# A change to a kernel

A Trainium2 kernel in Tile. Each change is traced through the code before it is run; then its result is given, and at the end why.

## The inputs

From the reference program:

~~~python
D_MODEL = 1024
BATCH = 1
SEQ = 1024
DEPTH = 1
ML_HEADS = 4
ML_DIM = 64
ML_WIDTH = ML_HEADS * ML_DIM
ML_CHUNK = 64
CONV_W = 4
DA_HEADS = 4
DA_QK_DIM = 32
DA_V_DIM = 2 * DA_QK_DIM
DA_WIDTH = DA_HEADS * DA_V_DIM
NSA_HEADS = 8
NSA_GROUPS = 2
NSA_REP = NSA_HEADS // NSA_GROUPS
NSA_DIM = 64
NSA_WIDTH = NSA_HEADS * NSA_DIM
NSA_KV = NSA_GROUPS * NSA_DIM
CMP_BLOCK = 32
CMP_STRIDE = 16
CMP_HIDDEN = 4 * NSA_DIM
SEL_BLOCK = 64
SEL_TOPK = 16
WINDOW = 512
Q_BLOCK = 128
D_MIX = ML_WIDTH + DA_WIDTH + NSA_WIDTH
D_FF = 4 * D_MODEL
EPS = 1e-6
FORCE_SCORE = 1e4
IN_SIZES = (ML_WIDTH, ML_WIDTH, ML_WIDTH, ML_WIDTH, ML_HEADS, ML_HEADS,
            2 * DA_HEADS * DA_QK_DIM, 2 * DA_HEADS * DA_QK_DIM, DA_WIDTH,
            NSA_WIDTH, NSA_KV, NSA_KV, NSA_KV, NSA_KV, NSA_KV, NSA_KV, 3 * NSA_HEADS)
IN_COLS = sum(IN_SIZES)
kernel_name = 'hybrid_mlstm_diffattn_nsa_block'
F32 = jnp.float32
_drawn_inputs = setup_inputs
def setup_inputs(seed: int = 0) -> dict:
    key = jax.random.key(seed)
    ks = jax.random.split(key, 18)
    def nrm(k, shape, scale):
        return jax.random.normal(k, shape, F32) * scale
    x = nrm(ks[0], (BATCH, SEQ, D_MODEL), 1.0)
    norm1 = 1.0 + nrm(ks[1], (DEPTH, D_MODEL), 0.02)
    w_in = nrm(ks[2], (DEPTH, D_MODEL, IN_COLS), D_MODEL ** -0.5)
    ml_conv = nrm(ks[3], (DEPTH, CONV_W, 2 * ML_WIDTH), CONV_W ** -0.5)
    ig_bias = nrm(ks[4], (DEPTH, ML_HEADS), 0.1)
    fg_bias = jnp.linspace(3.0, 6.0, ML_HEADS, dtype=F32)[None, :] + nrm(ks[5], (DEPTH, ML_HEADS), 0.01)
    ml_gate_bias = jnp.concatenate([ig_bias, fg_bias], axis=-1)
    ml_norm = 1.0 + nrm(ks[6], (DEPTH, ML_WIDTH), 0.02)
    da_lambda = nrm(ks[7], (DEPTH, 4, DA_QK_DIM), 0.1)
    da_norm = 1.0 + nrm(ks[8], (DEPTH, DA_WIDTH), 0.02)
    nsa_pe = nrm(ks[9], (DEPTH, 2, CMP_BLOCK, NSA_DIM), 0.1)
    nsa_w1 = nrm(ks[10], (DEPTH, 2, CMP_BLOCK * NSA_DIM, CMP_HIDDEN), (CMP_BLOCK * NSA_DIM) ** -0.5)
    nsa_w2 = nrm(ks[11], (DEPTH, 2, CMP_HIDDEN, NSA_DIM), CMP_HIDDEN ** -0.5)
    w_out = nrm(ks[12], (DEPTH, D_MIX, D_MODEL), D_MIX ** -0.5)
    norm2 = 1.0 + nrm(ks[13], (DEPTH, D_MODEL), 0.02)
    w_ff1 = nrm(ks[14], (DEPTH, D_MODEL, D_FF), D_MODEL ** -0.5)
    w_ff2 = nrm(ks[15], (DEPTH, D_FF, D_MODEL), D_FF ** -0.5)
    final_norm = 1.0 + nrm(ks[16], (D_MODEL,), 0.02)
    return {'x': x, 'norm1': norm1, 'w_in': w_in, 'ml_conv': ml_conv, 'ml_gate_bias': ml_gate_bias,
            'ml_norm': ml_norm, 'da_lambda': da_lambda, 'da_norm': da_norm, 'nsa_pe': nsa_pe,
            'nsa_w1': nsa_w1, 'nsa_w2': nsa_w2, 'w_out': w_out, 'norm2': norm2,
            'w_ff1': w_ff1, 'w_ff2': w_ff2, 'final_norm': final_norm}
def setup_inputs(seed=0):
    import zlib
    import numpy as np
    out = dict(_drawn_inputs(seed))
    spreads = {}
    factors = {'ml_norm': 83.631,
     'da_norm': 110.864,
     'nsa_pe': 38.638,
     'norm2': 12.252,
     'final_norm': 23.56,
     'nsa_w1': 3.465,
     'nsa_w2': 2.956}
    for name, (base, spread) in spreads.items():
        noise = np.random.default_rng([zlib.crc32(name.encode()), seed]).standard_normal(out[name].shape)
        drawn = base * np.exp(spread * noise) if base else spread * noise
        out[name] = jnp.asarray(drawn.astype(out[name].dtype))
    for name, factor in factors.items():
        out[name] = (out[name] * factor).astype(out[name].dtype)
    return out
~~~

## The kernel

This version passes the check below. Parts that the changes do not touch are left out, as marked.

~~~python
import math
from contextlib import ExitStack
import concourse.bass as bass
import concourse.tile as tile
from concourse import mybir
from concourse._compat import with_exitstack
F32 = mybir.dt.float32
F32R = mybir.dt.float32r
BF16 = mybir.dt.bfloat16
AF = mybir.ActivationFunctionType
ALU = mybir.AluOpType
AX = mybir.AxisListType
PSUM = bass.MemoryType.PSUM
P = 128
S = 1024
D = 1024
NT = S // P
KT = D // P
# ... lines 19 to 21 left out
LAM_INIT = 0.8 - 0.6 * math.exp(-0.3 * 0)
C_MLQ, C_MLK, C_MLV, C_MLO, C_MLI = 0, 256, 512, 768, 1024
C_DAQ, C_DAK, C_DAV = 1032, 1288, 1544
C_NSQ, C_KC, C_VC, C_KS, C_VS, C_KW, C_VW, C_NSG = 1800, 2312, 2440, 2568, 2696, 2824, 2952, 3080
# ... lines 26 to 49 left out
):
# ... lines 51 to 53 left out
    w_in_r = w_in[0].rearrange("(kt p) c -> p kt c", p=P)
    w_out_r = w_out[0].rearrange("(kt p) c -> p kt c", p=P)
    w1_r = w_ff1[0].rearrange("(kt p) c -> p kt c", p=P)
    w2_r = w_ff2[0].rearrange("(kt p) c -> p kt c", p=P)
    def rows_bc(src, n, off=0):
# ... lines 59 to 65 stand in the diff
    da_d = dr.tile([2, 2, 2, P, S], F32, name="da_d")
    nq_d = dr.tile([2, 4, P, S], F32, name="nq_d")
    UW = 1056
    def unit(name, shape=(P, 1024), dt=F32):
        v = up.tile([P, UW], dt, tag="u", name=name)[:, 0:math.prod(shape[1:])]
        return v.rearrange("p (a b) -> p a b", a=shape[1]) if len(shape) == 3 else v
    groups = {}
    turns = {}
    def bank(name, shape=(P, 512), tag="d"):
# ... lines 75 to 77 left out
        return mm.tile(list(shape), F32, tag=f"p{i}", name=name, bufs=1)
# ... lines 79 to 82 left out
    def merge(*streams):
        done = [0.0] * len(streams)
        pos = [0] * len(streams)
        total = [sum(c for c, _ in st) / w for st, w in streams]
        while True:
            live = [i for i, (st, _) in enumerate(streams) if pos[i] < len(st)]
            if not live:
                return
            i = min(live, key=lambda z: done[z] / max(total[z], 1e-9))
            c, fn = streams[i][0][pos[i]]
            pos[i] += 1
            done[i] += c
            fn()
    def merged(*streams):
        res = []
        def rec(c, fn):
            return c, (lambda: res.append((c, fn)))
        merge(*[([rec(c, fn) for c, fn in st], w) for st, w in streams])
        return res
    def small(name, n, dt=F32, p=P, bufs=None):
        return sm.tile([p, n], dt, tag=name, name=name, bufs=bufs)
    def hi_lo(src, hi, lo, scale=1.0):
        nc.scalar.activation(hi, src, AF.Copy, scale=scale)
# ... lines 106 to 109 left out
    ident = const.tile([P, P], F32, name="ident")
# ... lines 111 to 117 left out
    def rstd_of(name, ss, n, width):
        v = small(name + "_v", n)
        nc.vector.tensor_scalar(v, ss, 1.0 / width, EPS, op0=ALU.mult, op1=ALU.add)
        r = small(name + "_r", n)
        nc.gpsimd.tensor_tensor(r, v, mhalf[:, :n], op=ALU.pow)
        return r
    def norm_pre(name, xt, g_bc, t):
        junk = unit(f"{name}_j{t}")
        ss = small("n_ss", 1)
# ... lines 127 to 130 left out
    def norm_post(name, xs, dst_hi, dst_lo, t):
        h, tt = t // 4, t % 4
        for z in range(2):
            pt = bank(f"{name}_pt{t}_{z}", (P, 4, P))
            for k in range(4):
                kt = 4 * z + k
                nc.tensor.transpose(pt[:, k, :], xs[:, kt * P:(kt + 1) * P], ident)
            for u in range(2):
                hi = dst_hi[h][2 * z + u][:, :, tt * P:(tt + 1) * P]
                lo = dst_lo[h][2 * z + u][:, :, tt * P:(tt + 1) * P]
# ... lines 141 to 152 left out
    nc.sync.dma_start(g1, rows_bc(norm1, D))
    def T_mov(tiles, kt, h):
        return tiles[h][kt // 2][:, kt % 2, :]
    def T_stat(tiles, kt, t):
        tt = t % 4
        return tiles[t // 4][kt // 2][:, kt % 2, tt * P:(tt + 1) * P]
    NA = 264
    o_sb = [unit(f"o{i}", (P, 4, 256)) for i in range(2)]
# ... lines 161 to 173 stand in the diff
        def load():
            st["raw"] = [unit(f"{name}_raw{q}", (P, 4, NA)) for q in range(2)]
            for q in range(2):
                o = 0
                for c0, c in cols:
                    nc.sync.dma_start(st["raw"][q][:, :, o:o + c], w_in_r[:, 4 * q:4 * q + 4, c0:c0 + c])
                    o += c
        def split():
            st["w"] = [], []
            for q in range(2):
                wh = unit(f"{name}_hi{q}", (P, 4, NA), F32R)
                wl = unit(f"{name}_lo{q}", (P, 4, NA), F32R)
                hi_lo(st["raw"][q][:, :, 0:n], wh[:, :, 0:n], wl[:, :, 0:n])
                if g0 is not None:
                    hi_lo(wg[:, 4 * q:4 * q + 4, g0:g0 + 8], wh[:, :, n:n + 8], wl[:, :, n:n + 8])
                st["w"][0].append(wh)
                st["w"][1].append(wl)
        def tok(t):
            wh, wl = st["w"]
            pt = bank(f"{name}_p{t}")
            i = 0
            for kt in range(KT):
                for a, b in ((hTh, wh), (hTl, wh), (hTh, wl)):
                    nc.tensor.matmul(pt[:, :NA], T_stat(a, kt, t), b[kt // 4][:, kt % 4, :], start=(i == 0), stop=(i == 23))
                    i += 1
            evac(t, pt)
        return [(0.1, load), (0.1, split)] + [(2.7, lambda t=t: tok(t)) for t in range(NT)]
# ... lines 201 to 206 left out
    def evC(t, pt):
# ... lines 208 to 211 left out
    def evD(t, pt):
# ... lines 213 to 224 left out
    pB = proj_tok("pB", [(C_MLV, 256)], 0, evB)
# ... lines 226 to 229 left out
    for t in range(NT):
# ... lines 231 to 234 left out
        if t + 2 < NT:
            xs.append(norm_pre("n1", xts[t + 2], g1, t + 2))
        if t == 5:
            pB[0][1]()
        if t == 7:
            pB[1][1]()
        pA[2 + t]()
# ... lines 242 to 252 stand in the diff
            wh, wl = st["w"]
            pt = bank(f"{name}_p{h}")
            i = 0
            for kt in range(KT):
                for a, b in ((wh, hTh), (wl, hTh), (wh, hTl)):
                    nc.tensor.matmul(pt, a[:, kt, :], T_mov(b, kt, h), start=(i == 0), stop=(i == 23))
                    i += 1
            evac(h, pt)
        return [(0.1, load), (0.1, split), (5.2, lambda: half(0)), (5.2, lambda: half(1))]
    def run(tasks):
        for _, fn in tasks:
            fn()
    def ahead(groups, done=0):
        res = []
        for i, g in enumerate(groups):
            if i == 0:
                res += g[done:2]
                if len(groups) > 1:
                    res.append(groups[1][0])
            body = list(g[2:])
            nxt = []
            if i + 1 < len(groups):
                nxt.append((max(1, len(body) // 2) - 1, groups[i + 1][1]))
            if i + 2 < len(groups):
                nxt.append((max(1, len(body) // 2) - 1, groups[i + 2][0]))
            for z, tsk in enumerate(body):
                res += [f for at, f in nxt if at == z]
                res.append(tsk)
        return res
    cw = const.tile([P, 4, 4], F32, name="cw")
    with nc.allow_non_contiguous_dma("conv weights"):
        for j in range(4):
# ... lines 285 to 292 stand in the diff
            cv = unit(f"mlqk{j}")
            nc.vector.tensor_scalar(cv, zp, cw[:, j, 3:4], None, op0=ALU.mult)
            for d in range(1, 4):
                nc.vector.scalar_tensor_tensor(cv[:, d:S], zp[:, 0:S - d], cw[:, j, 3 - d:4 - d], cv[:, d:S],
                                               op0=ALU.mult, op1=ALU.add)
            nc.scalar.activation(cv, cv, AF.Silu)
            mlqk.append(cv)
        return proj_T(f"pml{j}", C_MLQ + P * j, ev)
    gmix = const.tile([P, 512], F32, name="gmix")
# ... lines 302 to 315 stand in the diff
                            pattern=[[1, P]], channel_multiplier=-1)
    NR = NT * 4
    identr = mlp.tile([NR, NR], F32R, name="identr", bufs=1)
    nc.vector.tensor_copy(identr, ident[0:NR, 0:NR])
    par = mlp.tile([NR, 2, 64], F32, name="par", bufs=1)
    nc.vector.tensor_reduce(par[:, :, 0:1], ident[0:NR, 0:NR].rearrange("p (n a) -> p a n", a=2), axis=AX.X, op=ALU.add)
    nc.vector.tensor_copy(par[:, :, 1:64], par[:, :, 0:1].to_broadcast([NR, 2, 63]))
    msk = mlp.tile([NR, 2 * NT], F32, name="msk", bufs=1)
    nc.vector.tensor_reduce(msk, ident[0:NR, 0:NR].rearrange("p (n a) -> p n a", a=2), axis=AX.X, op=ALU.add)
    def mrow(name, n=P, p=NR, dt=F32):
        return mlp.tile([p, n], dt, name=name, bufs=1)
# ... lines 327 to 369 left out
        p1 = bank("mlp1", tag="pre")
# ... lines 371 to 387 left out
    def pre_cols():
        pcol = bank("mlcol", tag="pre")
        for i, rows in enumerate((er, uT, bT)):
            nc.tensor.transpose(pcol[:, i * NR:(i + 1) * NR], rows, ident[0:NR, 0:NR])
        nc.vector.tensor_copy(cols.rearrange("p a c h -> p (a c h)"), pcol[:, 0:3 * NR])
        nc.vector.tensor_scalar(cols[:, 1], cols[:, 1], 0.125, None, op0=ALU.mult)
# ... lines 394 to 401 stand in the diff
    def ml_a(c):
        ck = slice(c * P, (c + 1) * P)
        pa = [bank(f"mla{c}_{a}", (P, 4, P), "ma") for a in range(2)]
        for h in range(4):
            nc.tensor.matmul(pa[h % 2][:, 2 + h // 2, :], identr[:, 4 * c + h:4 * c + h + 1].to_broadcast([NR, P]), cm,
# ... lines 407 to 428 left out
    def ml_b(c):
# ... lines 430 to 463 left out
        den = small("mlden", 4)
        nc.vector.scalar_tensor_tensor(den, num[:, :, 64], -1.0, num[:, :, 64], op0=ALU.mult, op1=ALU.max)
        nc.vector.tensor_tensor(den, den, cols[:, 2, c, :], op=ALU.max)
        nc.vector.reciprocal(den, den)
        y = mlp.tile([P, 256], F32, tag="y", name=f"mly{c}", bufs=2)
        nc.vector.tensor_tensor(y.rearrange("p (h d) -> p h d", h=4), num[:, :, 0:64],
# ... lines 470 to 476 stand in the diff
        if c + 1 < NT:
            ml_tasks.append((2.0, lambda c=c: ml_a(c + 1)))
        ml_tasks.append((2.2, lambda c=c: ml_b(c)))
    def proj_staged(nm, c0, dst, scale):
        d = {}
        def ev(h, pt):
            if h == 0:
                d["h"], d["l"] = unit(nm + "_sh", dt=F32R), unit(nm + "_sl", dt=F32R)
            hs = slice(512 * h, 512 * h + 512)
            hi_lo(pt, d["h"][:, hs], d["l"][:, hs], scale)
            if h == 1:
                nc.sync.dma_start(dst(0), f32(d["h"]))
                nc.sync.dma_start(dst(1), f32(d["l"]))
        return proj_T(nm, c0, ev)
    KH, KL = {}, {}
    def proj_keys(br, c0):
        bi = "sw".index(br)
        def ev(h, pt):
            if h == 0:
# ... lines 496 to 502 stand in the diff
                o = slice(64 - 64 * g, 128 - 64 * g)
                nc.scalar.copy(KH[br, g][r, hs], pt[r, :])
                nc.scalar.copy(KH[br, g][o, hs], pt[r, :])
                nc.vector.tensor_tensor(KL[br, g][0:64, hs], pt[r, :], f32(KH[br, g][r, hs]), op=ALU.subtract)
        return proj_T("k" + br, c0, ev)
    raws = {}
    def proj_cmp(nm, c0):
        def ev(h, pt):
            if h == 0:
                raws[nm] = [unit(f"{nm}T{g}") for g in range(2)]
            for g in range(2):
                dst = raws[nm][g]
                r = slice(64 * g, 64 * g + 64)
                eng = nc.scalar.copy if g == 0 else nc.vector.tensor_copy
                eng(dst[0:64, 512 * h:512 * h + 512], pt[r, :])
                if h == 0:
                    eng(dst[64:128, 0:511], pt[r, 1:512])
                else:
# ... lines 521 to 527 stand in the diff
    vcs = const.tile([P, 2, 2, 64], F32, name="vcs")
    def cmp_setup():
        nc.sync.dma_start(w2c, nsa_w2[0].rearrange("v (k p) d -> p v k d", p=P))
        pe_raw = unit("pe_raw")[0:32, 0:P]
        nc.sync.dma_start(pe_raw, nsa_pe[0].rearrange("v (a b) d -> (v a) (b d)", b=2))
        pe_ps = bank("pe_ps", tag="pre")
        nc.tensor.transpose(pe_ps[:, 0:32], pe_raw, ident[0:32, 0:32])
        nc.vector.tensor_copy(pe2.rearrange("p a b -> p (a b)"), pe_ps[:, 0:32])
        nc.gpsimd.memset(vcs, 0.0)
    def compress(v, nm):
        st = {}
        w1v = nsa_w1[0, v].rearrange("(a p) f -> p a f", p=P)
        def part(a4):
            if a4 == 0:
                st["pb"] = bank(f"cmp{nm}", tag="pre")
                st["w"] = []
                for i in range(2):
                    st["w"].append(unit(f"w1{nm}{i}", (P, 4, 256)))
                    nc.sync.dma_start(st["w"][i], w1v[:, 4 * i:4 * i + 4, :])
            elif a4 < 3:
                st["w"].append(unit(f"w1{nm}{a4 + 1}", (P, 4, 256)))
                nc.sync.dma_start(st["w"][a4 + 1], w1v[:, 4 * a4 + 4:4 * a4 + 8, :])
            pb, w1t = st["pb"], st["w"][a4]
            for aa in range(4):
                a = 4 * a4 + aa
                blk = small("blk", 2 * NCB)
                for g in range(2):
                    src = raws[nm][g].rearrange("p (c s) -> p c s", s=16)
                    o = (2 * a) // 16
                    nc.vector.tensor_scalar(blk[:, g * NCB:(g + 1) * NCB], src[:, o:o + NCB, (2 * a) % 16],
                                            pe2[:, v, a:a + 1], None, op0=ALU.add)
                nc.tensor.matmul(pb[0:2 * NCB, 0:256], blk, w1t[:, aa, :], start=(a == 0), stop=(a == 15))
        def fin():
            pb = st["pb"]
            gl_ = unit(f"gelu{nm}")
            hid, hb, g_t = (gl_[0:2 * NCB, 256 * i:256 * i + 256] for i in range(3))
# ... lines 564 to 576 left out
            po = bank(f"cmpo{nm}", tag="pre")
# ... lines 578 to 589 left out
            else:
                for g in range(2):
                    for m in range(2):
                        nc.tensor.matmul(po[0:NCB, g * 64:(g + 1) * 64],
                                         hid[:, m * 2 * NCB + g * NCB:m * 2 * NCB + (g + 1) * NCB],
                                         w2c[:, 1, m, :], start=(m == 0), stop=(m == 1))
                for r in range(2):
                    nc.vector.tensor_scalar(vcs[64 * r:64 * r + NCB, r].rearrange("p g d -> p (g d)"),
# ... lines 598 to 617 stand in the diff
    mlstk.close()
    mdiag = const.tile([P, P], BF16, name="mdiag")
    nc.gpsimd.memset(mdiag, 0.0)
    nc.gpsimd.affine_select(out=mdiag, in_=mdiag, compare_op=ALU.is_ge, fill=NEG, base=0,
                            pattern=[[-1, P]], channel_multiplier=1)
    mtail = const.tile([P, P], BF16, name="mtail")
    nc.gpsimd.memset(mtail, 0.0)
    nc.gpsimd.affine_select(out=mtail, in_=mtail, compare_op=ALU.is_gt, fill=NEG, base=0,
                            pattern=[[1, P]], channel_multiplier=-1)
    mcmp = const.tile([P, NT, 64], BF16, name="mcmp")
    nc.gpsimd.memset(mcmp, 0.0)
    nc.gpsimd.affine_select(out=mcmp, in_=mcmp, compare_op=ALU.is_ge, fill=NEG, base=-31,
# ... lines 630 to 645 stand in the diff
        lam_s = small("lam_s", 2, bufs=1)
        nc.vector.tensor_reduce(lam_s, lp, axis=AX.X, op=ALU.add)
        nc.scalar.activation(lam_s, lam_s, AF.Exp)
        nc.vector.tensor_tensor(nlam, lam_s[:, 1:2], lam_s[:, 0:1], op=ALU.subtract)
        nc.vector.tensor_scalar(nlam, nlam, -LAM_INIT, None, op0=ALU.add)
    dk = {}
    def da_keys(j):
        for jj in range(4):
            K = unit(f"dK{j}{jj}", dt=F32R)
            for b in range(2):
                src = da_d[1, j, b, 32 * jj:32 * jj + 32, :]
                nc.sync.dma_start(f32(K[64 * b:64 * b + 64]), bass.AP(tensor=src.tensor, offset=src.offset,
# ... lines 658 to 664 stand in the diff
                                                                 ap=[[S, 32], [32 * S, 4], [1, P]]))
        st["Q"] = Q
    def da_score(j, qt, hh, st):
        kl = P * (qt + 1)
        if hh == 0:
            st["rden"] = small("da_rden", 2, bufs=4)
# ... lines 671 to 673 left out
        for m in range(2):
            mp_ = 4 * j + 2 * hh + m
            Q, K = st["Q"][:, 2 * hh + m, :], dk[mp_]
            nm = small("da_nm", 2, bufs=8)
            s_ = []
            for z, n0 in enumerate(range(0, kl, 512)):
                n1 = min(n0 + 512, kl)
                b = bank(f"das{mp_}_{qt}_{z}", tag="ds")
                nc.tensor.matmul(b[:, 0:n1 - n0], Q, K[:, n0:n1], start=True, stop=(n1 < kl))
                if n1 == kl:
                    nc.tensor.matmul(b[:, n1 - n0 - P:n1 - n0], identb, mdiag, start=False, stop=True)
                nc.vector.tensor_reduce(nm[:, z:z + 1], b[:, 0:n1 - n0], axis=AX.X, op=ALU.max, negate=True)
# ... lines 686 to 692 stand in the diff
            ps_.append(p_)
        if kl > 512:
            nc.vector.tensor_tensor(dens[:, 0:2], dens[:, 0:2], dens[:, 2:4], op=ALU.add)
        rden = st["rden"]
        nc.vector.reciprocal(rden[:, hh:hh + 1], dens[:, 0:1])
        cf = small("da_cf", 1, bufs=4)
# ... lines 699 to 702 left out
        st["att"].append(ps_[0])
    def da_pv(j, qt, k0, st):
        n = min(4, qt + 1 - k0)
        if k0 == 0:
            st["po"] = bank(f"dao{j}_{qt}", tag="po")
        aT = []
        for hh in range(2):
# ... lines 710 to 716 stand in the diff
            kt = k0 + k
            for hh in range(2):
                h = 2 * j + hh
                nc.tensor.matmul(st["po"][64 * hh:64 * hh + 64, 0:P], dav[kt // 4][:, kt % 4, h * 64:(h + 1) * 64],
# ... lines 721 to 738 stand in the diff
        prev = None
        for qt in range(NT):
            st = sts[qt]
            sc_t = [(0.12 * (qt + 1) + 0.2, lambda qt=qt, hh=hh, st=st: da_score(j, qt, hh, st)) for hh in range(2)]
            if qt + 1 < NT:
                sc_t.insert(0, (0.1, lambda qt=qt: da_query(j, qt + 1, sts[qt + 1])))
            tasks += sc_t if prev is None else merged((sc_t, 1.0), (prev, 1.0))
            prev = [(0.44 * min(4, qt + 1 - k0), lambda qt=qt, k0=k0, st=st: da_pv(j, qt, k0, st))
                    for k0 in range(0, qt + 1, 4)] + [(0.1, lambda qt=qt, st=st: da_fin(j, qt, st))]
        return tasks + prev
    set_banks(d=(0, 1), ds=(2, 3, 4, 5), dt=(6,), po=(7,))
# ... lines 750 to 759 stand in the diff
            src = nq_d[z, 0, :, qt * P:(qt + 1) * P]
            nc.sync.dma_start(f32(dst), bass.AP(tensor=src.tensor, offset=src.offset,
                                                ap=[[S, 64], [64 * S, 8], [1, P]]))
        st["QS"], st["M2"] = QS, M2
        st["nm"] = small("ns_nm", 16, bufs=3)
        st["nm2"] = small("ns_nm2", 16, bufs=3)
        st["cf"] = small("ns_cf", 24, bufs=4)
    def ns_cmp(qt):
        st = ns_st[qt]
# ... lines 769 to 773 left out
            nc.tensor.matmul(o, st["QS"][:, h, :], kcs_h[:, g, :], start=True, stop=False)
            nc.tensor.matmul(o, st["QS"][:, h, :], kcs_l[:, g, :], start=False, stop=False)
            nc.tensor.matmul(o, identb, mcmp[:, qt, :], start=False, stop=True)
# ... lines 777 to 783 stand in the diff
                                 accum_out=dn[:, h:h + 1])
        nc.vector.tensor_scalar(dn, dn, 1e-30, None, op0=ALU.max)
        nc.vector.reciprocal(dn, dn)
        nc.vector.tensor_tensor(dn, dn, gt[:, :, 0], op=ALU.mult)
        nc.vector.tensor_tensor(pc, pc, dn[:, :, None].to_broadcast([P, 8, 64]), op=ALU.mult)
# ... lines 789 to 795 stand in the diff
            nc.tensor.matmul(py[:, h * 64:(h + 1) * 64], pcT[:, h // 2, :], vcs[:, h % 2, h // 4, :],
                             start=True, stop=True)
        nc.scalar.copy(st["y"], py)
    def ns_range(br, qt):
        k0 = 0 if br == "s" else max(0, qt - 4)
        return k0, qt + 1 - k0
    def ns_max(qt):
        st = ns_st[qt]
        tasks = []
        for bi, br in enumerate(("s", "w")):
            k0, nk = ns_range(br, qt)
            kl = nk * P
            for pi, off in enumerate(range(0, kl, 512)):
                w = min(512, kl - off)
                nb = 512 // w
                def piece(h0, bi=bi, br=br, pi=pi, off=off, w=w, nb=nb, k0=k0, kl=kl):
# ... lines 812 to 823 left out
                    dst = (st["nm"] if pi == 0 else st["nm2"])[:, 8 * bi + h0:8 * bi + h0 + n]
                    nc.vector.tensor_reduce(dst, mx_[:, 0:n * w].rearrange("p (h k) -> p h k", h=n), axis=AX.X,
                                            op=ALU.max, negate=True)
                    if pi == 1 and h0 + n >= 8:
                        a = st["nm"][:, 8 * bi:8 * bi + 8]
                        nc.vector.tensor_tensor(a, a, st["nm2"][:, 8 * bi:8 * bi + 8], op=ALU.min)
                for h0 in range(0, 8, nb):
                    tasks.append((0.42 * w * min(nb, 8) / 1000.0 + 0.05, lambda h0=h0, f=piece: f(h0)))
        def rows():
            pt = bank(f"nsr{qt}", tag="ch")
            nc.tensor.transpose(pt[0:16, 0:P], st["nm"], ident)
            mr = small("ns_mr", P, F32R, 16, bufs=2)
            nc.vector.tensor_copy(mr, pt[0:16, 0:P])
            for bi in range(2):
                nc.sync.dma_start(f32(st["M2"][64 + bi:65 + bi, :, :]), f32(mr[8 * bi:8 * bi + 8, :]))
        tasks.append((0.15, rows))
        return [(0.05, lambda: ns_q(qt))] + tasks + [(3.5, lambda: ns_cmp(qt))]
    def ns_attn(qt):
        st = ns_st[qt]
        units = [(bi, br, k) for bi, br in enumerate(("s", "w")) for k in range(ns_range(br, qt)[1])]
        tasks = []
# ... lines 845 to 851 stand in the diff
                nc.tensor.matmul(s_, KL[br, g][0:66, ks], st["M2"][0:66, gs, :], start=True, stop=False)
                nc.tensor.matmul(s_, KH[br, g][:, ks], st["QS"][:, gs, :], start=False, stop=True)
                nc.scalar.activation(pT[:, g, :], s_, AF.Exp)
            pv = pT.rearrange("p g (r q) -> p (g r) q", r=4)
            if k == nk - 1:
                nc.gpsimd.affine_select(out=pv, in_=pv, compare_op=ALU.is_ge, fill=0.0, base=0,
# ... lines 858 to 862 left out
        def pv_(bi, br, k):
            k0, nk = ns_range(br, qt)
            kt = k0 + k
            pT = st["p", br, k]
            if k == 0:
                st["o", br] = bank(f"nso{br}{qt}", tag="ot")
            for g in (1, 0):
                c0 = P * bi + 64 * g
# ... lines 871 to 888 stand in the diff
            tasks.append((0.9, lambda u=u: score(*u)))
            if i > 0:
                tasks.append((0.9, lambda u=units[i - 1]: pv_(*u)))
        tasks.append((0.9, lambda u=units[-1]: pv_(*u)))
        return tasks
    def ns_fin(qt):
        st = ns_st[qt]
# ... lines 896 to 903 stand in the diff
            nc.tensor.transpose(pt[:, r, :], dsb[:, r, :], ident)
        cf = st["cf"][:, 0:16].rearrange("p (b g r) -> p b g r", b=2, g=2)
        nc.vector.reciprocal(cf, pt.rearrange("p r (b g z) -> p b g r z", b=2, g=2)[:, :, :, :, 0])
        for bi in range(2):
            nc.vector.tensor_tensor(cf[:, bi], cf[:, bi], gt[:, :, :, 1 + bi], op=ALU.mult)
        y = st["y"]
        for bi, br in enumerate(("s", "w")):
# ... lines 911 to 917 stand in the diff
        if dbg and qt in (0, 5, 7):
            dbg(f"yns{qt}", y)
# ... lines 920 to 933 stand in the diff
        else:
            src = ns_st[t]["y"]
# ... lines 936 to 942 stand in the diff
            po = bank(f"wo{part}_{t}_{n}", tag="d")
            i = 0
            for k in range(4):
                for a, b in ((0, 0), (4, 0), (0, 1)):
                    nc.tensor.matmul(po, m_[:, a + k, :], wo[4 * part + k][b][:, ns_], start=(i == 0), stop=(i == 11))
                    i += 1
            nc.vector.tensor_tensor(x2[t][:, ns_], x2[t][:, ns_], po, op=ALU.add)
# ... lines 950 to 954 left out
    set_banks(st=(0, 1), ot=(2,), ch=(3,), mx=(4,), ds=(5, 6), dt=(5, 6), po=(7,))
# ... lines 956 to 963 left out
    for qt in range(NT):
# ... lines 965 to 972 left out
    set_banks(st=(0, 1), ot=(2,), ch=(3,), mx=(4, 5), d=(6, 7))
    later = [sum((fills[q] for q in range(DQ + 1)), [])] + [fills[q] for q in range(DQ + 1, NT)]
    for qt in range(DQ, NT):
# ... lines 976 to 982 left out
    nc.sync.dma_start(g2, rows_bc(norm2, D))
    for t in range(NT):
        xs = norm_pre("n2", x2[t], g2, t)
        if t % 4 == 0:
            for q in range(4):
# ... lines 988 to 994 stand in the diff
    def ff_load(c):
        fs = slice(c * FC, (c + 1) * FC)
        r1 = [unit(f"f1r{c}_{i}", (P, 4, FC)) for i in range(2)]
        res = []
        for i in range(2):
            nc.sync.dma_start(r1[i], w1_r[:, 4 * i:4 * i + 4, fs])
            a = ffp.tile([P, 4, FC], F32R, tag="w1", name=f"f1h{c}_{i}", bufs=6)
            b = ffp.tile([P, 4, FC], F32R, tag="w1", name=f"f1l{c}_{i}", bufs=6)
            hi_lo(r1[i], a, b)
            res.append((a, b))
        return res
    def ff_load2(c):
        res = []
        for i in range(2):
            r2 = unit(f"f2r{c}_{i}")
            nc.sync.dma_start(r2, w2_r[:, 2 * c + i, :])
            a = unit(f"f2h{c}_{i}", dt=F32R)
            b = unit(f"f2l{c}_{i}", dt=F32R)
            hi_lo(r2, a, b)
            res.append((a, b))
        return res
    def ff1(c, w):
        res = []
        for m in range(2):
            ah = unit(f"ah{c}_{m}", dt=F32R)
            al = unit(f"al{c}_{m}", dt=F32R)
            for h in range(2):
                pt = bank(f"ff1_{c}_{m}_{h}")
                i = 0
                for kt in range(KT):
                    wh, wl = (w[kt // 4][z][:, kt % 4, m * P:(m + 1) * P] for z in range(2))
# ... lines 1026 to 1062 left out
    for t in range(NT):
        junk = unit(f"fj{t}")
        ss = small("n_ss", 1)
# ... lines 1066 to 1072 left out
def kernel(**inputs):
# ... lines 1074 to 1080 left out
    for name in _INS:
        a = _np.ascontiguousarray(inputs[name])
        arrays[f"in_{name}_dram"] = a
        args.append(nc.dram_tensor(f"in_{name}_dram", a.shape, _mybir.dt.from_np(a.dtype), kind="ExternalInput").ap())
    for i, (shape, dtype) in enumerate(_OUTS):
        dt = _mybir.dt.from_np(_np.dtype(dtype))
        args.append(nc.dram_tensor(f"out_{i}_dram", shape, dt, kind="ExternalOutput").ap())
# ... lines 1088 to 1091 left out
~~~

## The check

Each version is built for the chip and then run in the instruction-level simulator with its race detector on. The run must end, and the outputs must be finite and agree with the reference within bounds. A version can fail by a data race, a semaphore race, a deadlock, NaN or inf, wrong values, a read of memory that it has not written, or a refusal by the build. The simulator fills memory that was never written with NaN and refuses most reads of bytes that still belong to an earlier tile. Tile gives a tile its slot at its first write; tiles of one tag take their slots in the order in which the code first writes them, while other ready work may be reordered; a deadlock over slots is found when the kernel is built. The race detector takes semaphore waits and drains, with what follows from them, as order. Queue order serves between TensorE's matmuls and transposes, except in the row-tile case below; on another engine it does not order a compute instruction's write after an earlier compute instruction's read, whatever the distance. It also counts as data races, when nothing orders them, two engines on one PSUM bank and 32-partition quadrant, reads included; two matmuls from different row tiles of one tiling mode into one bank and quadrant; and two Pool instructions in which different Q7 cores both read or both write the same 16 partitions, the cores being counted from each operand's start partition. A wait on an engine's compute instruction covers its earlier compute instructions. Most reads of SBUF or PSUM bytes last written under another tensor's name are refused, padding included.

## Change 1, to the kernel above

~~~diff
--- before.py
+++ after.py
@@ -59,7 +59,7 @@
         return bass.AP(tensor=src.tensor, offset=src.offset + off, ap=[[0, P], [1, n]])
     const = ctx.enter_context(tc.tile_pool(name="const", bufs=1))
     sm = ctx.enter_context(tc.tile_pool(name="sm", bufs=3))
-    up = ctx.enter_context(tc.tile_pool(name="up", bufs=37))
+    up = ctx.enter_context(tc.tile_pool(name="up", bufs=32))
     mm = ctx.enter_context(tc.tile_pool(name="mm", bufs=6, space=PSUM))
     dr = ctx.enter_context(tc.tile_pool(name="dr", bufs=1, space=bass.MemoryType.DRAM))
     ymd_d = dr.tile([S, 512], F32, name="ymd_d")
@@ -161,13 +161,15 @@
     dav, vsw = [], []
     gif = const.tile([P, NT, 8], F32, name="gif")
     gns = const.tile([P, NT, 24], F32, name="gns")
+    wstk = ExitStack()
+    wT = wstk.enter_context(tc.tile_pool(name="wT", bufs=2))
     mlstk = ExitStack()
     mlp = mlstk.enter_context(tc.tile_pool(name="mlp", bufs=2, side="right"))
     vaug = mlp.tile([P, NT, 4, 65], F32, name="vaug", bufs=1)
     nc.gpsimd.memset(vaug[:, :, :, 64:65], 1.0)
     gb = const.tile([P, 8], F32, name="gb")
     nc.sync.dma_start(gb, rows_bc(ml_gate_bias, 8))
-    wg = const.tile([P, KT, 24], F32, name="wg")
+    wg = mlp.tile([P, KT, 24], F32, name="wg", bufs=1)
     def proj_tok(name, cols, g0, evac):
         st = {}
         n = sum(c for _, c in cols)
@@ -242,11 +244,11 @@
     def proj_T(name, c0, evac):
         st = {}
         def load():
-            st["raw"] = unit(f"{name}_raw", (P, KT, P))
+            st["raw"] = wT.tile([P, KT, P], F32, tag="raw", name=f"{name}_raw", bufs=2)
             nc.sync.dma_start(st["raw"], w_in_r[:, :, c0:c0 + P])
         def split():
-            wh = unit(f"{name}_hi", (P, KT, P), F32R)
-            wl = unit(f"{name}_lo", (P, KT, P), F32R)
+            wh = wT.tile([P, KT, P], F32R, tag="hi", name=f"{name}_hi", bufs=2)
+            wl = wT.tile([P, KT, P], F32R, tag="lo", name=f"{name}_lo", bufs=2)
             hi_lo(st["raw"], wh, wl)
             st["w"] = wh, wl
         def half(h):
@@ -285,8 +287,11 @@
             nc.sync.dma_start(cw[:, j, :], ml_conv[0].rearrange("w (j p) -> p j w", p=P)[:, j, :])
     mlqk = []
     def ml_conv_silu(j):
-        zp = unit(f"zp{j}")
+        z_ = []
         def ev(h, pt):
+            if h == 0:
+                z_.append(unit(f"zp{j}"))
+            zp = z_[0]
             nc.scalar.copy(zp[:, 512 * h:512 * h + 512], pt)
             if h == 0:
                 return
@@ -302,14 +307,14 @@
     nc.sync.dma_start(gmix[:, 0:256], rows_bc(ml_norm, 256))
     nc.sync.dma_start(gmix[:, 256:512], rows_bc(da_norm, 256))
     nc.vector.tensor_scalar(gmix[:, 256:512], gmix[:, 256:512], 1.0 - LAM_INIT, None, op0=ALU.mult)
-    def head_norm(name, sq, y, dst, goff):
+    def head_norm(name, sq, y, dst, goff, n):
         nc.vector.tensor_tensor(sq, y, y, op=ALU.mult)
-        ss = small(name + "_hs", 4)
-        nc.vector.tensor_reduce(ss, sq.rearrange("p (h d) -> p h d", h=4), axis=AX.X, op=ALU.add)
-        r = rstd_of("h", ss, 4, 64)
-        y3 = y.rearrange("p (h d) -> p h d", h=4)
-        nc.vector.tensor_tensor(y3, y3, r[:, :, None].to_broadcast([P, 4, 64]), op=ALU.mult)
-        nc.gpsimd.tensor_tensor(dst, y, gmix[:, goff:goff + 256], op=ALU.mult)
+        ss = small(name + "_hs", n)
+        nc.vector.tensor_reduce(ss, sq.rearrange("p (h d) -> p h d", h=n), axis=AX.X, op=ALU.add)
+        r = rstd_of(name, ss, n, 64)
+        y3 = y.rearrange("p (h d) -> p h d", h=n)
+        nc.vector.tensor_tensor(y3, y3, r[:, :, None].to_broadcast([P, n, 64]), op=ALU.mult)
+        nc.gpsimd.tensor_tensor(dst, y, gmix[:, goff:goff + 64 * n], op=ALU.mult)
     tri = mlp.tile([P, P], F32, name="tri", bufs=1)
     nc.gpsimd.memset(tri, 1.0)
     nc.gpsimd.affine_select(out=tri, in_=tri, compare_op=ALU.is_ge, fill=0.0, base=0,
@@ -394,8 +399,10 @@
         nc.vector.tensor_scalar(msk, msk, er[:, P - 1:P], None, op0=ALU.mult)
         nc.tensor.matmul(pcol[:, 128:128 + 2 * NT], par.rearrange("p a m -> p (a m)"), msk, start=True, stop=True)
         nc.vector.tensor_copy(slast.rearrange("p c j -> p (c j)"), pcol[:, 128:128 + 2 * NT])
+    pC = proj_tok("pC", [(C_DAV, 256)], 8, evC)
+    pD = proj_tok("pD", [(C_VS, P), (C_VW, P)], 16, evD)
     pre = [(1.0, f) for f in (pre_gates, pre_cumsum, pre_rows, pre_stab, pre_weights, pre_cols)]
-    merge((ahead([pB] + [ml_conv_silu(j) for j in range(4)], done=2), 1.0), (pre, 1.0))
+    merge((ahead([pB, pC, pD] + [ml_conv_silu(j) for j in range(4)], done=2), 1.0), (pre, 2.0))
     mlq, mlk = mlqk[:2], mlqk[2:]
     cst = [None]
     ml_st = {}
@@ -470,7 +477,7 @@
                                 den[:, :, None].to_broadcast([P, 4, 64]), op=ALU.mult)
         nc.vector.tensor_tensor(y, y, o_sb[c // 4][:, c % 4, :], op=ALU.mult)
         yv = o_sb[c // 4][:, c % 4, :]
-        head_norm("ml", mlp.tile([P, 256], F32, tag="sq", name=f"mlsq{c}", bufs=1), y, yv, 0)
+        head_norm("ml", mlp.tile([P, 256], F32, tag="sq", name=f"mlsq{c}", bufs=1), y, yv, 0, 4)
         nc.sync.dma_start(ymd_d[c * P:(c + 1) * P, 0:256], yv)
     ml_tasks = [(2.0, lambda: ml_a(0))]
     for c in range(NT):
@@ -496,7 +503,7 @@
                 for g in range(2):
                     KH[br, g] = unit(f"KH{br}{g}", dt=F32R)
                     KL[br, g] = unit(f"KL{br}{g}", dt=F32R)
-                    nc.gpsimd.tensor_copy(KL[br, g][64:96, :], ident[64:96, 64 + bi:65 + bi].to_broadcast([32, S]))
+                    nc.vector.tensor_copy(KL[br, g][64:96, :], ident[64:96, 64 + bi:65 + bi].to_broadcast([32, S]))
             hs = slice(512 * h, 512 * h + 512)
             for g in range(2):
                 r = slice(64 * g, 64 * g + 64)
@@ -521,7 +528,7 @@
                     eng(dst[64:128, 511:1023], pt[r, :])
         return proj_T(nm, c0, ev)
     NCB = 63
-    w2c = const.tile([P, 2, 2, 64], F32, name="w2c")
+    w2c = mlp.tile([P, 2, 2, 64], F32, name="w2c", bufs=1)
     pe2 = const.tile([P, 2, 16], F32, name="pe2")
     kcs_h = const.tile([P, 2, 64], F32R, name="kcs_h")
     kcs_l = const.tile([P, 2, 64], F32R, name="kcs_l")
@@ -598,20 +605,18 @@
                                             po[0:NCB, 0:P], 0.5, None, op0=ALU.mult)
         return [(1.8, lambda a4=a4: part(a4)) for a4 in range(4)] + [(0.5, fin)]
     cmp_setup()
-    pC = proj_tok("pC", [(C_DAV, 256)], 8, evC)
-    pD = proj_tok("pD", [(C_VS, P), (C_VW, P)], 16, evD)
     das = {(n, j): proj_staged(f"da{n}{j}", c0 + P * j, lambda z, n=n, j=j: da_d["qk".index(n), j, z],
                                32.0 ** -0.5 if n == "q" else 1.0) for j in range(2) for n, c0 in (("q", C_DAQ), ("k", C_DAK))}
     nqs = [proj_staged(f"nq{j}", C_NSQ + P * j, lambda z, j=j: nq_d[z, j], 0.125) for j in range(4)]
     kds = [proj_keys("s", C_KS), proj_keys("w", C_KW)]
     gk, gv = proj_cmp("kc", C_KC), proj_cmp("vc", C_VC)
-    fill = [gk, pC, gv, pD, das["q", 0], das["k", 0], das["q", 1], das["k", 1]]
+    fill = [gk, gv, das["q", 0], das["k", 0], das["q", 1], das["k", 1]]
     tk = ahead(fill + nqs + kds)
-    cut_k, cut_v = tk.index(gk[-1]) + 1, tk.index(gv[-1]) + 1
-    cut_d, cut_e = tk.index(pD[-1]) + 1, tk.index(das["k", 1][-1]) + 1
+    cut_k, cut_v, cut_d = (tk.index(g[-1]) + 1 for g in (gk, das["q", 0], das["k", 1]))
     tx = tk[:cut_k] + merged((tk[cut_k:cut_v], 1.0), (compress(0, "kc"), 1.0))
-    tx += merged((tk[cut_v:cut_d], 1.0), (compress(1, "vc"), 1.0)) + tk[cut_d:cut_e]
-    tq = tk[cut_e:]
+    cut_e = tk.index(das["q", 1][-1]) + 1
+    tx += merged((tk[cut_v:cut_e], 1.0), (compress(1, "vc"), 1.0)) + tk[cut_e:cut_d]
+    tq = tk[cut_d:]
     set_banks(d=(0, 1), ma=(2, 3), mn=(4, 5), mk=(6,), pre=(7,))
     run(tx[:5])
     merge((tx[5:], 1.0), (ml_tasks, 1.1))
@@ -630,16 +635,15 @@
                             pattern=[[P, NT], [-16, 64]], channel_multiplier=1)
     ones32 = const.tile([P, 32], F32, name="ones32")
     nc.vector.memset(ones32, 1.0)
-    wstk = ExitStack()
-    wk = wstk.enter_context(tc.tile_pool(name="wk", bufs=2, side="right"))
-    def half(name, shape, dt=F32):
-        return wk.tile(shape, dt, tag="h", name=name, bufs=9)
-    yda = []
+    dstk = ExitStack()
+    wkd = dstk.enter_context(tc.tile_pool(name="wkd", bufs=2, side="right"))
+    def dtile(name, shape, tag, dt=F32):
+        return wkd.tile(shape, dt, tag=tag, name=name, bufs={"big": 4, "hd": 3, "dq": 2}[tag])
     nlam = const.tile([P, 1], F32, name="nlam")
     def da_lam():
-        lam_in = half("lam_in", [P, P], F32)
+        lam_in = dtile("lam_in", [P, P], "hd")
         nc.sync.dma_start(lam_in, rows_bc(da_lambda, P))
-        lam_p = half("lam_p", [P, P], F32)
+        lam_p = dtile("lam_p", [P, P], "hd")
         l4 = lam_in.rearrange("p (a d) -> p a d", a=4)
         lp = lam_p[:, 0:64].rearrange("p (a d) -> p a d", a=2)
         nc.vector.tensor_tensor(lp, l4[:, 0:4:2, :], l4[:, 1:4:2, :], op=ALU.mult)
@@ -658,7 +662,7 @@
                                                                      ap=[[0, 2], [S, 32], [1, S]]))
             dk[4 * j + jj] = K
     def da_query(j, qt, st):
-        Q = half(f"dQ{j}_{qt}", [P, 4, P], F32R)
+        Q = dtile(f"dQ{j}_{qt}", [P, 4, P], "dq", F32R)
         for i in range(4):
             src = da_d[0, j, i % 2, :, qt * P:(qt + 1) * P]
             nc.sync.dma_start(f32(Q[32 * i:32 * i + 32]), bass.AP(tensor=src.tensor, offset=src.offset,
@@ -686,7 +690,7 @@
                 s_.append((b, n0, n1))
             if len(s_) == 2:
                 nc.vector.tensor_tensor(nm[:, 0:1], nm[:, 0:1], nm[:, 1:2], op=ALU.min)
-            p_ = wk.tile([P, S], F32, tag="big", name=f"dap{mp_}_{qt}", bufs=5) if j == 0 else unit(f"dap{mp_}_{qt}")
+            p_ = dtile(f"dap{mp_}_{qt}", [P, S], "big")
             for z, (b, n0, n1) in enumerate(s_):
                 nc.scalar.activation(p_[:, n0:n1], b[:, 0:n1 - n0], AF.Exp, bias=nm[:, 0:1],
                                      accum_out=dens[:, 2 * z + m:2 * z + m + 1])
@@ -710,7 +714,7 @@
             pt = bank(f"daT{j}_{qt}_{k0}_{hh}", tag="dt")
             for k in range(n):
                 nc.tensor.transpose(pt[:, k * P:(k + 1) * P], st["att"][hh][:, (k0 + k) * P:(k0 + k + 1) * P], ident)
-            a_ = half(f"daPT{j}_{qt}_{k0}_{hh}", [P, 512], F32)
+            a_ = dtile(f"daPT{j}_{qt}_{k0}_{hh}", [P, 512], "hd")
             nc.scalar.copy(a_[:, :n * P], pt[:, :n * P])
             aT.append(a_)
         for k in range(n):
@@ -721,18 +725,14 @@
                                  aT[hh][:, k * P:(k + 1) * P], start=(kt == 0), stop=(kt == qt))
     def da_fin(j, qt, st):
         po = st["po"]
-        oT = half(f"daoT{j}_{qt}", [P, P], F32)
+        oT = dtile(f"daoT{j}_{qt}", [P, P], "hd")
         nc.scalar.copy(oT, po[:, 0:P])
         nc.tensor.transpose(po[:, P:2 * P], oT, ident)
-        if j == 0 and qt % 4 == 0:
-            yda.append(unit(f"yda{qt // 4}", (P, 4, 256)))
-        yv = yda[qt // 4][:, qt % 4, :]
-        nc.vector.tensor_tensor(yv[:, j * P:(j + 1) * P].rearrange("p (h d) -> p h d", h=2),
-                                po[:, P:2 * P].rearrange("p (h d) -> p h d", h=2),
+        y = dtile(f"day{j}_{qt}", [P, 3, P], "hd")
+        nc.vector.tensor_tensor(y[:, 0].rearrange("p (h d) -> p h d", h=2), po[:, P:2 * P].rearrange("p (h d) -> p h d", h=2),
                                 st["rden"][:, :, None].to_broadcast([P, 2, 64]), op=ALU.mult)
-        if j == 1:
-            head_norm("da", half(f"dasq{qt}", [P, 256]), yv, yv, 256)
-            nc.sync.dma_start(ymd_d[qt * P:(qt + 1) * P, 256:512], yv)
+        head_norm("da", y[:, 1], y[:, 0], y[:, 2], 256 + P * j, 2)
+        nc.sync.dma_start(ymd_d[qt * P:(qt + 1) * P, 256 + P * j:256 + P * (j + 1)], y[:, 2])
     def da_tasks(j):
         sts = [dict() for _ in range(NT)]
         tasks = [(0.1, lambda: da_query(j, 0, sts[0]))]
@@ -750,10 +750,15 @@
     da_lam()
     da_keys(0)
     merge((tq, 1.0), (da_tasks(0), 1.0))
+    wstk.close()
+    nstk = ExitStack()
+    wkn = nstk.enter_context(tc.tile_pool(name="wkn", bufs=2))
+    def ntile(name, shape, tag):
+        return wkn.tile(shape, F32, tag=tag, name=name, bufs={"pt": 3, "acc": 4, "hc": 3, "ot": 2, "y": 3}[tag])
     ns_st = [dict() for _ in range(NT)]
     def ns_q(qt):
         st = ns_st[qt]
-        st["y"] = half(f"yns{qt}", [P, 512], F32)
+        st["y"] = ntile(f"yns{qt}", [P, 512], "y")
         QS = unit(f"QS{qt}", (P, 8, P), F32R)
         M2 = unit(f"M2{qt}", (P, 8, P), F32R)
         for dst, z in ((QS[0:64], 0), (QS[64:128], 1), (M2[0:64], 0)):
@@ -777,7 +782,7 @@
         nmc = small("nmc", 8)
         nc.vector.tensor_reduce(nmc, sps.rearrange("p (h c) -> p h c", h=8), axis=AX.X, op=ALU.max, negate=True)
         nc.vector.tensor_scalar(nmc, nmc, 1e29, None, op0=ALU.min)
-        pc = half(f"pc{qt}", [P, 8, 64], F32)
+        pc = ntile(f"pc{qt}", [P, 8, 64], "hc")
         dn = small("nsd", 8, bufs=2)
         for h in range(8):
             nc.scalar.activation(pc[:, h, :], sps[:, h * 64:(h + 1) * 64], AF.Exp, bias=nmc[:, h:h + 1],
@@ -789,7 +794,7 @@
         pt = bank(f"nscT{qt}", tag="ch")
         for j in range(4):
             nc.tensor.transpose(pt[:, j * P:(j + 1) * P], pc[:, 2 * j:2 * j + 2, :].rearrange("p a c -> p (a c)"), ident)
-        pcT = half(f"pcT{qt}", [P, 4, P], F32)
+        pcT = ntile(f"pcT{qt}", [P, 4, P], "hc")
         nc.scalar.copy(pcT.rearrange("p j q -> p (j q)"), pt)
         py = bank(f"nscy{qt}", tag="ch")
         for h in range(8):
@@ -845,7 +850,7 @@
         def score(bi, br, k):
             k0, nk = ns_range(br, qt)
             ks = slice((k0 + k) * P, (k0 + k + 1) * P)
-            pT = wk.tile([P, 1024], F32, tag="big", name=f"nsp{br}{qt}_{k}", bufs=5).rearrange("p (g c) -> p g c", g=2)
+            pT = ntile(f"nsp{br}{qt}_{k}", [P, 1024], "pt").rearrange("p (g c) -> p g c", g=2)
             for g in range(2):
                 gs = slice(4 * g, 4 * g + 4)
                 s_ = bank(f"nst{br}{qt}_{k}_{g}", tag="st")
@@ -871,18 +876,18 @@
                 nc.tensor.matmul(st["o", br][64 * g:64 * g + 64, :], vsw[kt // 4][:, kt % 4, c0:c0 + 64], pT[:, g, :],
                                  start=(k == 0), stop=(k == nk - 1))
             if nk == 1:
-                st["acc", br] = pT
+                st["acc", br] = [pT[:, g, :] for g in range(2)]
             elif k == 1:
-                acc = unit(f"acc{br}{qt}", (P, 2, 512))
-                nc.gpsimd.tensor_tensor(acc[:, 0], st["p", br, 0][:, 0], pT[:, 0], op=ALU.add)
-                nc.vector.tensor_tensor(acc[:, 1], st["p", br, 0][:, 1], pT[:, 1], op=ALU.add)
+                acc = [ntile(f"acc{br}{qt}_{g}", [P, 512], "acc") for g in range(2)]
+                nc.gpsimd.tensor_tensor(acc[0], st["p", br, 0][:, 0], pT[:, 0], op=ALU.add)
+                nc.vector.tensor_tensor(acc[1], st["p", br, 0][:, 1], pT[:, 1], op=ALU.add)
                 st["acc", br] = acc
             elif k > 1:
                 acc = st["acc", br]
-                nc.gpsimd.tensor_tensor(acc[:, 0], acc[:, 0], pT[:, 0], op=ALU.add)
-                nc.vector.tensor_tensor(acc[:, 1], acc[:, 1], pT[:, 1], op=ALU.add)
+                nc.gpsimd.tensor_tensor(acc[0], acc[0], pT[:, 0], op=ALU.add)
+                nc.vector.tensor_tensor(acc[1], acc[1], pT[:, 1], op=ALU.add)
             if k == nk - 1:
-                oT = half(f"nsoT{br}{qt}", [P, 4, P], F32)
+                oT = ntile(f"nsoT{br}{qt}", [P, 4, P], "ot")
                 nc.scalar.copy(oT.rearrange("p r q -> p (r q)"), st["o", br])
                 st["oT", br] = oT
         for i, u in enumerate(units):
@@ -896,8 +901,8 @@
         gt = gns[:, qt, :].rearrange("p (g r b) -> p g r b", g=2, b=3)
         pd = bank(f"nsd{qt}", tag="ch")
         for i, (br, g) in enumerate((b, g) for b in ("s", "w") for g in range(2)):
-            nc.tensor.matmul(pd[32 * i:32 * i + 32, :], ones32, st["acc", br][:, g, :], start=True, stop=True)
-        dsb = half(f"dsb{qt}", [P, 4, P], F32)
+            nc.tensor.matmul(pd[32 * i:32 * i + 32, :], ones32, st["acc", br][g], start=True, stop=True)
+        dsb = ntile(f"dsb{qt}", [P, 4, P], "hc")
         nc.scalar.copy(dsb.rearrange("p r q -> p (r q)"), pd)
         pt = bank(f"nsdT{qt}", (P, 4, P), "ch")
         for r in range(4):
@@ -911,7 +916,7 @@
             pt = bank(f"nsy{br}{qt}", (P, 4, P), "ch")
             for r in range(4):
                 nc.tensor.transpose(pt[:, r, :], st["oT", br][:, r, :], ident)
-            tmp = half(f"ytmp{br}{qt}", [P, 2, 4, 64], F32)
+            tmp = ntile(f"ytmp{br}{qt}", [P, 2, 4, 64], "hc")
             nc.vector.tensor_tensor(tmp, pt.rearrange("p r (g d) -> p g r d", g=2),
                                     cf[:, bi, :, :, None].to_broadcast([P, 2, 4, 64]), op=ALU.mult)
             nc.gpsimd.tensor_tensor(y, y, tmp.rearrange("p g r d -> p (g r d)"), op=ALU.add)
@@ -920,14 +925,14 @@
     x2 = []
     wo = {}
     def wo_load(kt):
-        raw = unit(f"wor{kt}")
+        raw = dtile(f"wor{kt}", [P, 1024], "big")
         nc.sync.dma_start(raw, w_out_r[:, kt, :])
         hi, lo = unit(f"woh{kt}", dt=F32R), unit(f"wol{kt}", dt=F32R)
         hi_lo(raw, hi, lo)
         wo[kt] = hi, lo
     def wo_part(part, t):
         if part == 0:
-            src = half(f"ymd{t}", [P, 512], F32)
+            src = dtile(f"ymd{t}", [P, 512], "dq")
             nc.sync.dma_start(src, ymd_d[t * P:(t + 1) * P, :])
             x2.append(unit(f"x2_{t}"))
             nc.sync.dma_start(x2[t], x[t * P:(t + 1) * P, :])
@@ -936,7 +941,7 @@
         pt = bank(f"mT{part}_{t}", (P, 4, P), "ch")
         for k in range(4):
             nc.tensor.transpose(pt[:, k, :], src[:, k * P:(k + 1) * P], ident)
-        m_ = unit(f"mT{part}_{t}", (P, 8, P), F32R)
+        m_ = dtile(f"mT{part}_{t}", [P, 8, P], "big", F32R)
         hi_lo(pt, m_[:, 0:4, :], m_[:, 4:8, :])
         for n in range(2):
             ns_ = slice(512 * n, 512 * n + 512)
@@ -988,7 +993,8 @@
                 h2h[t // 4][q] = unit(f"h2h{t // 4}_{q}", (P, 2, 512), F32R)
                 h2l[t // 4][q] = unit(f"h2l{t // 4}_{q}", (P, 2, 512), F32R)
         norm_post("n2", xs, h2h, h2l, t)
-    wstk.close()
+    nstk.close()
+    dstk.close()
     ffp = ctx.enter_context(tc.tile_pool(name="ffp", bufs=2, side="right"))
     FC = 256
     NF = DFF // FC
~~~

### Trace

**Step 1. Hunks in order.**
1. `up` goes from 37 to 32 slots of 1056 × 4 = 4224 bytes.
2. Left pool `wT` opens before `mlp`, and `wg` moves from `const` to `mlp`.
3. `proj_T` tiles move from tag `u` to `wT` tags `raw`, `hi` and `lo`, two each.
4. `zp` is taken inside `ev`.
5. `head_norm` gets a width `n` and per-name small tags.
6. `pC` and `pD` move into the first merge.
7. The `KL` fill moves from Pool to Vector.
8. `w2c` goes to `mlp`, and the fill list and its cuts change.
9. `wk` is replaced by `wkd` (`big` 4, `hd` 3, `dq` 2). Every DA probability tile is `big`, for j=1 too.
10. `da_fin` normalises per j, and `yda` is gone.
11. `wT` closes and `wkn` opens: `pt` 3, `acc` 4, `hc` 3, `ot` 2, `y` 3.
12. `acc` is split per g, and `wo_load`/`wo_part` use `dtile`.
13. `nstk` and `dstk` close before `ffp`.

**Step 2. `wT` rotation.** `ahead` emits the split of group i+1 and then the load of group i+2 before a task of body i. The hi slot for i+1 was last read by body i-1, which is already emitted. The raw slot for i+2 was read by split i, also emitted. `run(tx[:5])` covers gk load, gk split, gv load, gv split and the q0 load. The third raw reuses gk's slot, which gk's split has finished with. Two of each suffice.

**Step 3. Lifetimes of moved tiles.** `wg` is read in `split` of the token projections. `pC` and `pD` now run in the first merge, before `mlstk.close()`. `w2c` is written in `cmp_setup` and read in `fin` of `compress`, all inside `tx`, which also ends before `mlstk.close()`. `zp` is created at h=0 and read at h=1 through `z_[0]`. Each of these has its writer first.

**Step 4. Cuts.** With `fill = [gk, gv, q0, k0, q1, k1]`, `compress(1, "vc")` starts after `das["q", 0]`, hence after gv. `cut_d` ends at k1, so `da_keys(0)` and `da_query` find their `da_d` parts written.

**Step 5. Do 32 `u` slots hold?** In the DA j=0 phase: hT 16, `dav` 2, `vsw` 2, `dK` 4 and KH/KL 8 make 32, with staged pairs freed by their stores. In the ml phase the sum is 26 (hT 16, `o_sb` 2, `dav` 2, `vsw` 2, `mlqk` 4) plus four raws, two w1 and two staged, which is 34. The printed ml tasks take no `u` tile and use banks 2 to 6. They can be scheduled ahead and free six slots, so that block resolves. The `wo` schedule is left out.

**Step 6. Space.** `up` drops 21120 bytes and `wT` adds 24576. In the NSA phase, `wkd` (16384 + 6144 + 4096 = 26624) plus `wkn` (12288 + 8192 + 6144 + 4096 + 6144 = 36864) replaces `wk` (9 × 2048 + 5 × 4096 = 38912). Net of `up` that is +3456, less 1792 for `wg` and `w2c`. The full total cannot be formed from the printed lines.

**Step 7. Tags `hd` and `dq`.** `da_pv` holds two `hd` tiles. `da_fin` takes `oT`, then `y`, and each ends at a transpose or a store. In `dq`, Q(qt+1) is written while Q(qt) lives, and Q(qt+2) comes after the scores of qt. Both counts fit.

**Step 8. Tag `big`, four slots.** `da_score` writes `p_` for m=0 and m=1, keeps `ps_[0]` in `st["att"]`, and leaves it live until the last `da_pv` of that qt. The question is whether both scores of qt fit beside the attention tiles of qt-1. Running `merged((sc_t, 1.0), (prev, 1.0))`:
- qt=1: sc costs .1, .44, .44 (.98); prev .44, .1 (.54). The order is query, pv, s0, s1, fin. The old tiles are free by s1.
- qt=4: prev is 1.76, .1. The single pv again precedes s0.
- qt=5: sc .1, .92, .92 (1.94); prev 1.76, .44, .1 (2.30). After the query (.05), pv(k0=0) brings prev to .77. s0 brings sc to .53, so s1 is next, before pv(k0=4).

At s1 of qt=5 the live tiles are two of `att` from qt=4, one `att` from hh=0 and `p_` for m=0, which makes four. `p_` for m=1 is the fifth. The old `wk` count for j=0 was `bufs=5`, and j=1 used `unit`.

**Step 9. Can pv(k0=4) overtake for j=0?** The banks are `ds=(2, 3, 4, 5), dt=(6,), po=(7,)`. The transposes write `dt`, their copies write `hd`, and neither needs `ds` or `big`. The scheduler may run them early, and that frees both tiles. The j=0 pass survives with four.

**Step 10. The same for j=1.** The printed banks are `ds=(5, 6), dt=(5, 6), po=(7,)`, each a tag with `bufs=1`. At qt=5, kl = 768, so m=1 of s1 writes two `ds` banks, z=0 and z=1. Both are kept in `s_` until the `Exp` reads them. `bank`'s turn lines are left out, but two score banks live together over a two-bank group must be p5 and p6.

The cycle is then:
- the `Exp` for m=1 waits for a `big` slot;
- the slot needs `st["att"]` of qt=4 released, which needs the transposes of `da_pv(1, 4, 4)`;
- those write `bank(..., tag="dt")`, p5 or p6, first written after the score banks in code order;
- p5 and p6 are released only after the blocked `Exp`.

The m=0 tile cannot leave either, because it is combined with m=1. `att` of hh=0 awaits the pv of qt=5, which is later still. Other streams preserve the relative order of these tasks, and `wo` tiles in `big` could only take slots away. qt=6 (s1 at .52 against .64) and qt=7 (s1 at .50 against .55) repeat the pattern.

**Step 11. Remaining places.** `acc` split per g has two tiles per branch and four slots. For nk=1 the list holds views of pT. The `KL` fill on Vector copies SBUF to SBUF, which is legal. In `da_fin` the `y[:, 2]` written by Pool is stored by a DMA that Tile orders.

**Step 12. Weighing.** The slot-and-bank cycle at j=1, qt=5 follows from the printed counts on every schedule that keeps tag order. It would be met while the kernel is built. The uncertain parts are the hidden `bank` lines and the exact space total. The forecast is a deadlock over slots.

Verdict before the run: it deadlocks (chance of passing: 12 in 100).

### Result

The version deadlocked.

~~~text
DeadlockException: Deadlock detected!
Tile accs2_0_5277 (needed by I-5279, InstTensorTensor from kernel.py::882) is waiting for a slot of tag 'acc' of pool 'wkn' (bufs=4); all of that tag's slots are held by accs1_0_5044, accs1_1_5045, accw1_0_5118, accw1_1_5119.
Tile nstw2_1_0_5614 (needed by I-5615, InstMatmult from kernel.py::857) is waiting for a slot of tag 'p0' of pool 'mm' (bufs=1); all of that tag's slots are held by nstw2_0_0_5344.
Tile daT1_4_4_0_5050 (needed by I-5051, InstMatmult from kernel.py::716) is waiting for a slot of tag 'p5' of pool 'mm' (bufs=1); all of that tag's slots are held by das7_5_0_5025.
Tile daT1_4_4_1_5054 (needed by I-5055, InstMatmult from kernel.py::716) is waiting for a slot of tag 'p6' of pool 'mm' (bufs=1); all of that tag's slots are held by das7_5_1_5028.
Tile nspw2_0_5343 (needed by I-5347, InstActivation from kernel.py::859) is waiting for a slot of tag 'pt' of pool 'wkn' (bufs=3); all of that tag's slots are held by nsps2_0_5124, nsps2_1_5183, nsps2_2_5238.
Tile nstw2_1_1_5618 (needed by I-5619, InstMatmult from kernel.py::857) is waiting for a slot of tag 'p1' of pool 'mm' (bufs=1); all of that tag's slots are held by nstw2_0_1_5348.
Tile dap7_5_5033 (needed by I-5034, InstActivation from kernel.py::695) is waiting for a slot of tag 'big' of pool 'wkd' (bufs=4); all of that tag's slots are held by dap4_4_4769, dap4_5_4990, dap6_4_4812, dap6_5_5021.
Tile nsoTs2_5496 (needed by I-5497, InstTensorCopy from kernel.py::891) is waiting for a slot of tag 'ot' of pool 'wkn' (bufs=2); all of that tag's slots are held by nsoTs1_5048, nsoTw1_5122.
Tile ymd0_5741 (needed by I-5742, InstDMACopy from kernel.py::936) is waiting for a slot of tag 'dq' of pool 'wkd' (bufs=2); all of that tag's slots are held by dQ1_6_4869, dQ1_7_5085.
Tile yns3_4704 (needed by I-4978, InstTensorCopy from kernel.py::803) is waiting for a slot of tag 'y' of pool 'wkn' (bufs=3); all of that tag's slots are held by yns0_3950, yns1_4076, yns2_4239.
[cut]
~~~

## Why change 1 failed

Another version passed the same check. Against the failing version (the hunks that bear on the fault; 6 others are left out):

~~~diff
--- before.py
+++ after.py
@@ -62,7 +62,7 @@
     up = ctx.enter_context(tc.tile_pool(name="up", bufs=32))
     mm = ctx.enter_context(tc.tile_pool(name="mm", bufs=6, space=PSUM))
     dr = ctx.enter_context(tc.tile_pool(name="dr", bufs=1, space=bass.MemoryType.DRAM))
-    ymd_d = dr.tile([S, 512], F32, name="ymd_d")
+    mix_d = dr.tile([2, S, 512], F32, name="mix_d")
     da_d = dr.tile([2, 2, 2, P, S], F32, name="da_d")
     nq_d = dr.tile([2, 4, P, S], F32, name="nq_d")
     UW = 1056
@@ -637,8 +635,11 @@
     nc.vector.memset(ones32, 1.0)
     dstk = ExitStack()
     wkd = dstk.enter_context(tc.tile_pool(name="wkd", bufs=2, side="right"))
+    gda = wkd.tile([P, 256], F32, name="gda", bufs=1)
+    nc.sync.dma_start(gda, rows_bc(da_norm, 256))
+    nc.vector.tensor_scalar(gda, gda, 1.0 - LAM_INIT, None, op0=ALU.mult)
     def dtile(name, shape, tag, dt=F32):
-        return wkd.tile(shape, dt, tag=tag, name=name, bufs={"big": 4, "hd": 3, "dq": 2}[tag])
+        return wkd.tile(shape, dt, tag=tag, name=name, bufs={"big": 5, "hd": 3, "dq": 2}[tag])
     nlam = const.tile([P, 1], F32, name="nlam")
     def da_lam():
         lam_in = dtile("lam_in", [P, P], "hd")
@@ -920,6 +921,7 @@
             nc.vector.tensor_tensor(tmp, pt.rearrange("p r (g d) -> p g r d", g=2),
                                     cf[:, bi, :, :, None].to_broadcast([P, 2, 4, 64]), op=ALU.mult)
             nc.gpsimd.tensor_tensor(y, y, tmp.rearrange("p g r d -> p (g r d)"), op=ALU.add)
+        nc.sync.dma_start(mix_d[1, qt * P:(qt + 1) * P, :], y)
         if dbg and qt in (0, 5, 7):
             dbg(f"yns{qt}", y)
     x2 = []
@@ -932,12 +934,10 @@
         wo[kt] = hi, lo
     def wo_part(part, t):
         if part == 0:
-            src = dtile(f"ymd{t}", [P, 512], "dq")
-            nc.sync.dma_start(src, ymd_d[t * P:(t + 1) * P, :])
             x2.append(unit(f"x2_{t}"))
             nc.sync.dma_start(x2[t], x[t * P:(t + 1) * P, :])
-        else:
-            src = ns_st[t]["y"]
+        src = dtile(f"mix{part}_{t}", [P, 512], "dq")
+        nc.sync.dma_start(src, mix_d[part, t * P:(t + 1) * P, :])
         pt = bank(f"mT{part}_{t}", (P, 4, P), "ch")
         for k in range(4):
             nc.tensor.transpose(pt[:, k, :], src[:, k * P:(k + 1) * P], ident)
~~~

The message's central cycle is in `da_score` for j=1, qt=5. With `"big": 4`, the holders are `dap4_4`, `dap6_4` (both heads' attention of qt=4), `dap4_5` and `dap6_5`, and `dap7_5` is the fifth. By the task weights, the second score comes before `da_pv(1, 4, 4)`: 1.02/1.94 = 0.526 is below 1.76/2.30 = 0.765. That `da_pv` would free the qt=4 tiles, but its `daT1_4_4_0` and `daT1_4_4_1` need p5 and p6. These are held by `das7_5_0` and `das7_5_1` until the blocked `Exp`. The earlier kernel used `bufs=5` for j=0 and `unit` for j=1.

A second cycle is likely. `yns3` waits for `yns0` to `yns2`, whose last reader was `wo_part(1, t)`. That transpose uses a `ch` bank, as `nscy3` does, and is emitted later than I-5742, while the copy into `yns3` is I-4978. Before, `half` had nine slots.

The repair cures both: `"big": 5`, and the store to `mix_d[1]`, which `wo_part` reloads, so `y` is released early. The rule that a slot is taken at a tile's first write, in code order, is stated with the check; the message shows the holders.

On a chip. The build stops while the instructions are being ordered, so no program exists and nothing reaches a chip.

The trace in hindsight. The forecast was right. Step 8's count of four live `big` tiles and step 10's p5/p6 cycle decided it, and the message names the same tiles and banks. One detail of step 3 is false and harmless: `cmp_setup()`, which writes `w2c`, is called before `tx` is built, not inside it, so the write still comes first. The result settles the left-out `bank` lines behind step 10: both score banks and both transpose banks are p5 and p6. It is consistent with step 9, since every DA tile printed as waiting is of j=1, though the list is cut. Step 11 closed `acc` on one block's life; `accs2_0` waits on the slots of qt=1, probably downstream. The trace listed `y` 3 in step 1 but did not follow `st["y"]` to `wo_part`, so the likely second cycle was missed. Steps 5 and 6 left the `wo` schedule and the space total open.

To carry over. When a change cuts a tag's slots or moves tiles from a large shared tag to a small one, replay the merged task order at the longest trips, count tiles live at each first write, and check whether the reader that frees a slot needs a PSUM bank held by the blocked work. Follow each long-lived tile, such as an output row block, to its last reader.
